# A change to a kernel

A Trainium2 kernel in Tile. Each change is traced through the code before it is run; then its result is given, and at the end why.

## The inputs

From the reference program:

~~~python
D_MODEL = 1024
BATCH = 1
SEQ = 256
DEPTH = 2
CTX_LEN = 256
GRID_W = 64
BLOCK = 128
HEAD_DIM = 64
ROPE_THETA = 10000.0
EPS = 1e-6
ML_HEADS = 4
ML_DIM = 128
ML_WIDTH = ML_HEADS * ML_DIM
WIN_Q_HEADS = 8
WIN_KV_HEADS = 2
WINDOW = 128
WIN_WIDTH = WIN_Q_HEADS * HEAD_DIM
WIN_KV_WIDTH = WIN_KV_HEADS * HEAD_DIM
GLB_Q_HEADS = 8
GLB_KV_HEADS = 2
GLB_WIDTH = GLB_Q_HEADS * HEAD_DIM
GLB_KV_WIDTH = GLB_KV_HEADS * HEAD_DIM
N_BRANCH = 3
BRANCH_WIDTH = 512
D_FF = ((8 * D_MODEL + 3 * 256 - 1) // (3 * 256)) * 256
SPLITS = (ML_WIDTH, ML_WIDTH, ML_WIDTH, ML_WIDTH, 2 * ML_HEADS, 2 * ML_HEADS,
          WIN_WIDTH, WIN_KV_WIDTH, WIN_KV_WIDTH,
          GLB_WIDTH, GLB_KV_WIDTH, GLB_KV_WIDTH,
          N_BRANCH * D_MODEL)
D_IN = sum(SPLITS)
ML_F_OFF = 4 * ML_WIDTH + 2 * ML_HEADS
kernel_name = 'hybrid_mlstm_swa_axial_gqa_dit'
_drawn_inputs = setup_inputs
def setup_inputs(seed: int = 0) -> dict:
    key = jax.random.key(seed)
    ks = jax.random.split(key, 24)
    f32 = jnp.float32
    def lin(k, shape, fan_in):
        return jax.random.normal(k, shape, f32) * fan_in ** -0.5
    def gain(k, shape):
        return 1.0 + 0.05 * jax.random.normal(k, shape, f32)
    b_in = 0.02 * jax.random.normal(ks[8], (DEPTH, D_IN), f32)
    f_bias = 3.0 + 3.0 * jax.random.uniform(ks[9], (DEPTH, 2 * ML_HEADS), f32)
    b_in = b_in.at[:, ML_F_OFF:ML_F_OFF + 2 * ML_HEADS].set(f_bias)
    return {
        'x': jax.random.normal(ks[0], (BATCH, SEQ, D_MODEL), f32),
        'c': jax.random.normal(ks[1], (BATCH, D_MODEL), f32),
        'ctx': jax.random.normal(ks[2], (BATCH, CTX_LEN, D_MODEL), f32),
        'c_ctx': jax.random.normal(ks[3], (D_MODEL,), f32),
        'w_mod': lin(ks[4], (DEPTH, D_MODEL, 6 * D_MODEL), D_MODEL),
        'b_mod': 0.02 * jax.random.normal(ks[5], (DEPTH, 6 * D_MODEL), f32),
        'norm1_g': gain(ks[6], (DEPTH, D_MODEL)),
        'w_in': lin(ks[7], (DEPTH, D_MODEL, D_IN), D_MODEL),
        'b_in': b_in,
        'ml_norm_g': gain(ks[10], (DEPTH, ML_HEADS, ML_DIM)),
        'win_sink': jax.random.normal(ks[11], (DEPTH, WIN_Q_HEADS), f32),
        'qn_g': gain(ks[12], (DEPTH, HEAD_DIM)),
        'kn_g': gain(ks[13], (DEPTH, HEAD_DIM)),
        'w_br': lin(ks[14], (DEPTH, N_BRANCH, BRANCH_WIDTH, D_MODEL), BRANCH_WIDTH),
        'w_o': lin(ks[15], (DEPTH, D_MODEL, D_MODEL), D_MODEL),
        'norm2_g': gain(ks[16], (DEPTH, D_MODEL)),
        'w_ff1': lin(ks[17], (DEPTH, D_MODEL, D_FF), D_MODEL),
        'w_ff3': lin(ks[18], (DEPTH, D_MODEL, D_FF), D_MODEL),
        'w_ff2': lin(ks[19], (DEPTH, D_FF, D_MODEL), D_FF),
        'final_g': gain(ks[20], (D_MODEL,)),
    }
def setup_inputs(seed=0):
    import zlib
    import numpy as np
    out = dict(_drawn_inputs(seed))
    spreads = {}
    factors = {'ml_norm_g': 4.197, 'win_sink': 8.0, 'qn_g': 8.0, 'kn_g': 8.0}
    for name, (base, spread) in spreads.items():
        noise = np.random.default_rng([zlib.crc32(name.encode()), seed]).standard_normal(out[name].shape)
        drawn = base * np.exp(spread * noise) if base else spread * noise
        out[name] = jnp.asarray(drawn.astype(out[name].dtype))
    for name, factor in factors.items():
        out[name] = (out[name] * factor).astype(out[name].dtype)
    return out
~~~

## The kernel

This version passes the check below. Parts that the changes do not touch are left out, as marked.

~~~python
from contextlib import ExitStack, nullcontext
import numpy as np
import concourse.bacc as bacc
import concourse.bass as bass
import concourse.tile as tile
from concourse import mybir
from concourse.bass_utils import run_bass_kernel_spmd
F32 = mybir.dt.float32
F32R = mybir.dt.float32r
AF = mybir.ActivationFunctionType
ALU = mybir.AluOpType
I32 = mybir.dt.int32
BF16 = mybir.dt.bfloat16
PSUM = bass.MemoryType.PSUM
AHEAD = 2
RS_MAGIC, RS_B, RS_C = float(0x5F1FFFF9), 2.38924456, 0.703952253
RS_K = 0.5 * RS_C
D = 1024
SEQ = 256
CTX = 256
T = SEQ + CTX
DEPTH = 2
NKB = 8
HD = 64
EPS = 1e-6
WINDOW = 128
GRID_W = 64
NH = 4
DFF = 2816
NFF = DFF // 128
THIRDS = ((0, 8), (8, 8), (16, 6))
NEG = -1.0e30
B_Q, B_K, B_V, B_O = 0, 4, 8, 12
B_WQ, B_WK, B_WV = 16, 20, 21
B_GQ, B_GK, B_GV = 22, 26, 27
B_G = 28
NW_IN = 52
B_IF = NW_IN
NB_IN = NW_IN + 1
C_ID, C_ONE, C_BD, C_MOD, C_COS, C_SIN = 0, 128, 129, 131, 133, 389
C_MA, C_MB, C_SUM, C_STRIP, C_IFS = 645, 773, 901, 965, 1028
NCST = 1156
P_BIN = 0
P_BMOD = P_BIN + 2 * NB_IN
P_N1 = P_BMOD + 2 * 48
P_N2 = P_N1 + 16
P_FG = P_N2 + 16
P_MLG = P_FG + 8
P_QN = P_MLG + 8
P_KN = P_QN + 2
P_SINK = P_KN + 2
P_C = P_SINK + 16
NSP = P_C + 16
LATE = {2: 4, 5: 4}
MOD1 = 12
LATE0 = 8
EARLY = (1, 2, 3, 4, 5, 5, 5, 5)
WARM = (30, 10, 0, 0, 0, 0, 0, 0, 0)
FFN_MODS, OUT_MODS = 2, 6
URGENT = 50
MSB = ((2, 3), (0, 1))
class Blank:
    def __getattr__(self, _):
        return self
    def __call__(self, *args, **kwargs):
        return self
    def __getitem__(self, _):
        return self
class Net:
    def __init__(self, nc, tc, es, io, out, plan=None):
        self.nc, self.tc, self.io, self.out = nc, tc, io, out
        self.n = 0
        self.plan, self.used, self.sent, self.ready, self.ahead = plan, [], 0, {}, 0
        pool = lambda name, bufs, **kw: es.enter_context(tc.tile_pool(name=name, bufs=bufs, **kw))
        self.cp = pool("cp", 1)
        self.pools = {
            "wraw": pool("wraw", 5), "wlo": pool("wlo", 8), "whi": pool("whi", 8),
            "hx": pool("hx", 16), "m": pool("m", 9), "y": pool("y", 16), "wk": pool("wk", 5), "pt": pool("pt", 4),
            "q": pool("q", 19), "n": pool("n", 3), "g": pool("g", 2), "h": pool("h", 6),
            "sm": pool("sm", 12), "sn": pool("sn", 6), "sc": pool("sc", 8),
        }
        for name, bufs in (("mm", 3), ("s", 2), ("tr", 2), ("acc", 1)):
            self.pools[name] = pool(name, bufs, space=PSUM)
        self.cst = self.cp.tile([128, NCST], F32, name="cst")
        self.sp = self.cp.tile([128, NSP], F32, name="sp")
        self.X = self.cp.tile([128, NKB, T], F32, name="X")
        self.hb = self.cp.tile([128, 2, NW_IN - B_O], F32, name="hb")
        self.b1 = self.cp.tile([128, 8], F32, name="b1")
        self.gk = self.cp.tile([128, 52], F32, name="gk")
        self.gqb = self.cp.tile([128, 8], F32, name="gqb")
        self.hmg = self.cp.tile([128, 8], F32, name="hmg")
        self.nsk = self.cp.tile([128, 16], F32, name="nsk")
        self.sel = self.cp.tile([128, 64], F32R, name="sel")
        self.sel2 = self.cp.tile([128, 8], F32R, name="sel2")
        self.dup = self.cp.tile([128, 48], F32, name="dup")
        self.low = self.cp.tile([128, 1], F32, name="low")
        self.ident = self.cst[:, C_ID:C_ID + 128]
        self.ones = self.cst[:, C_ONE:C_ONE + 1]
        self.bd = self.cst[:, C_BD:C_BD + 2]
        self.cos = self.cst[:, C_COS:C_COS + 256]
        self.sin = self.cst[:, C_SIN:C_SIN + 256]
    def t(self, tag, shape, dt=F32):
        self.n += 1
        return self.pools[tag].tile(shape, dt, tag=tag, name=f"{tag}{self.n}")
    def big(self, tag, dt=F32):
        return self.t(tag, [128, 512], dt)
    def mm(self, out, a, b, start, stop):
        self.nc.tensor.matmul(out, a, b, start=start, stop=stop)
    def mm3(self, out, ah, al, bh, bl, start, stop):
        self.mm(out, ah, bh, start, False)
        self.mm(out, ah, bl, False, False)
        self.mm(out, al, bh, False, stop)
    def split_weights(self, hi, lo, raw, src):
        self.nc.sync.dma_start(raw, src)
        self.split(hi, lo, raw)
    def weights(self, name, idx, kb=8, width=128):
        key = (name, idx, kb, width)
        self.used.append(key)
        if self.plan is None:
            return [(self.nc, self.nc)] * (kb * 128 // width)
        while self.sent < min(len(self.plan), len(self.used) + self.ahead):
            k = self.plan[self.sent]
            self.ready[k] = self.fetch(*k)
            self.sent += 1
        return self.ready.pop(key)
    def fetch(self, name, idx, kb, width):
        n = kb * 128
        w = []
        for c in range(0, n, 512):
            m = min(512, n - c)
            raw, hi, lo = self.big("wraw"), self.big("whi", F32R), self.big("wlo", F32R)
            self.split_weights(hi[:, :m], lo[:, :m], raw[:, :m], self.io[name][idx][:, c:c + m])
            w += [(hi[:, k:k + width], lo[:, k:k + width]) for k in range(0, m, width)]
        return w
    def weights_halves(self, name, idx, tag):
        w = []
        for c in range(2):
            raw = self.big("pt")
            hi = self.big(tag, F32R)
            lo = self.big(tag, F32R)
            self.split_weights(hi, lo, raw, self.io[name][idx][:, 512 * c:512 * c + 512])
            w += [(hi[:, 128 * k:128 * k + 128], lo[:, 128 * k:128 * k + 128]) for k in range(4)]
        return w
    def gemm(self, ps, w, xs, c0, c1, koff=0):
        for k, (xh, xl) in enumerate(xs):
            hi, lo = w[koff + k]
            self.mm3(ps[:, :c1 - c0], hi, lo, xh[:, c0:c1], xl[:, c0:c1], k == 0, k == len(xs) - 1)
    def gemms(self, pss, ws, xs, c0, c1):
        for k, (xh, xl) in enumerate(xs):
            for ps, w in zip(pss, ws):
                self.mm3(ps[:, :c1 - c0], w[k][0], w[k][1], xh[:, c0:c1], xl[:, c0:c1], k == 0, k == len(xs) - 1)
    def split(self, hi, lo, x):
        nc = self.nc
        nc.scalar.activation(out=hi, in_=x, func=AF.Copy)
        return nc.vector.tensor_tensor(out=lo, in0=x, in1=hi.bitcast(F32), op=ALU.subtract)
    def rms_columns(self, parts, n, inv, cols, nc_):
        nc = self.nc
        nt = n // 128
        w = nt * nc_
        pa = self.big("tr")
        for b in range(nt):
            for i, p in enumerate(parts):
                self.mm(pa[:, b * nc_:b * nc_ + nc_], p[:, 128 * b:128 * b + 128], cols, i == 0, i == len(parts) - 1)
        return self.rsqrt(pa[:, :w], inv, *[self.t("sn", [128, 8])[:, :w] for _ in range(3)])
    def rsqrt(self, x, inv, ms, y, t):
        nc = self.nc
        nc.vector.tensor_scalar(out=ms, in0=x, scalar1=inv, scalar2=EPS, op0=ALU.mult, op1=ALU.add)
        nc.vector.tensor_scalar(out=y.bitcast(I32), in0=ms.bitcast(I32), scalar1=-0.5, scalar2=RS_MAGIC,
                                op0=ALU.mult, op1=ALU.add)
        nc.vector.tensor_tensor(out=t, in0=ms, in1=y, op=ALU.mult)
        nc.vector.tensor_tensor(out=t, in0=t, in1=y, op=ALU.mult)
        nc.vector.scalar_tensor_tensor(out=y, in0=t, scalar=-RS_B, in1=y, op0=ALU.add, op1=ALU.mult)
        nc.vector.scalar_tensor_tensor(out=t, in0=ms, scalar=RS_C * RS_C, in1=y, op0=ALU.mult, op1=ALU.mult)
        nc.vector.tensor_tensor(out=t, in0=t, in1=y, op=ALU.mult)
        nc.vector.scalar_tensor_tensor(out=y, in0=t, scalar=-3.0, in1=y, op0=ALU.add, op1=ALU.mult)
        return y
    def inv_rms(self, parts, n, inv, cols, nc_, tag):
        nt = n // 128
        y = self.rms_columns(parts, n, inv, cols, nc_)
        pr = self.big(tag)
        for b in range(nt):
            for g in range(nc_):
                m = 128 // nc_
                self.mm(pr[g * m:g * m + m, 128 * b:128 * b + 128],
                        y[:, b * nc_ + g:b * nc_ + g + 1].to_broadcast([128, m]), self.ident, True, True)
        return pr[:, :n]
    def setup(self):
# ... lines 188 to 209 left out
        self.m1 = self.cp.tile([128, 80, 2], F32, name="m1")
        self.m2 = self.cp.tile([128, 48, 2], F32, name="m2")
        late = [self.m1[:, 8 * i:8 * i + 8, :] for i in range(10)]
        self.mod = [[self.cp.tile([128, 8, 2], F32, name=f"mod{i}") for i in range(2)] + late[:4], late[4:]]
    def mod_rows(self, g):
# ... lines 215 to 224 left out
        mr = self.t("h", [128, 256])
        nc.scalar.activation(out=mr, in_=pm[:, :256], func=AF.Copy)
        self.pending.append((g, mr, self.sel_out[:, 4 * g:4 * g + 4]))
    def mod_finish(self, keep=0):
        while len(self.pending) > keep:
            self.mod_columns(*self.pending.pop(0))
    def mod_dve_start(self):
        self.cb = [[self.big("q") for _ in range(2)] for _ in range(2)]
        for v in range(2):
            for c in range(2):
                t = self.cb[v][c]
                self.nc.sync.dma_start(t, self.io["cc"][v:v + 1, 512 * c:512 * c + 512].to_broadcast([128, 512]))
                self.nc.scalar.activation(out=t, in_=t, func=AF.Silu)
    def mod_dve(self, blk):
        nc = self.nc
        for c in range(2):
            raw = self.big("q")
            nc.sync.dma_start(raw, self.io["w_mod1"][blk][:, 512 * c:512 * c + 512])
            junk = self.t("h", [128, 512], BF16)
            sums = (self.m1[:, blk], self.m2[:, blk if blk < 32 else blk - 32])
            for v in range(2):
                nc.vector.scalar_tensor_tensor(out=junk if v == 0 else raw, in0=raw, scalar=1.0, in1=self.cb[v][c],
                                               op0=ALU.mult, op1=ALU.mult, accum_out=sums[c][:, v:v + 1])
# ... lines 248 to 263 left out
    def urgent(self, k):
        return nullcontext() if self.plan is None else self.tc.high_priority(k)
    def after(self, ins):
        return nullcontext() if self.plan is None else self.tc.issue_after(getattr(ins, "ins", ins))
    def mod_upto(self, end):
        for blk in range(self.mods, end):
            self.mod_dve(blk)
            if blk + 1 in (24, 32, 80):
                self.mod_dve_end({24: 0, 32: 24, 80: 32}[blk + 1], blk + 1)
        self.mods = max(self.mods, end)
    def mod_columns(self, g, mr, pt):
        nc = self.nc
        for c in range(2):
            self.mm(pt[:, 2 * c:2 * c + 2], mr[:, 128 * c:128 * c + 128], self.cst[:, C_MOD:C_MOD + 2], True, True)
        nc.vector.tensor_scalar(out=self.mod[0][0][:, g, :], in0=pt[:, 0:2],
                                scalar1=self.sp[:, P_BMOD + g:P_BMOD + g + 1], scalar2=None, op0=ALU.add)
        nc.vector.tensor_scalar(out=self.mod[0][1][:, g, :], in0=pt[:, 2:4], scalar1=self.b1[:, g:g + 1],
                                scalar2=self.gk[:, g:g + 1], op0=ALU.add, op1=ALU.mult)
    def sumsq(self, parts, j, c0, c1, on_dve=False):
        nc = self.nc
        n = c1 - c0
# ... lines 285 to 292 left out
        else:
            parts.append(sq)
    def stream_rstd(self, parts, n, tag="acc"):
        return self.inv_rms(parts, n, 1.0 / D, self.ones, 1, tag)
    def new_hx(self):
        return [(self.big("hx", F32R), self.big("hx", F32R)) for _ in range(NKB)]
    def make_hx(self, hx, l, sh, sc, j, c0, c1, r, roff):
        nc = self.nc
        u = self.t("h", [128, 256])[:, :c1 - c0] if c1 - c0 <= SEQ else self.big("wk")
        nc.vector.tensor_tensor(out=u, in0=self.X[:, j, c0:c1], in1=r[:, c0 - roff:c1 - roff], op=ALU.mult)
        self.modulate(hx, l, sh, sc, j, c0, c1, u)
        return u
    def modulate(self, hx, l, sh, sc, j, c0, c1, u):
        for v, (a, b) in enumerate(((0, SEQ), (SEQ, T))):
            a, b = max(a, c0), min(b, c1)
            if a < b:
                self.nc.scalar.activation(out=u[:, a - c0:b - c0], in_=u[:, a - c0:b - c0], func=AF.Identity,
                                               scale=self.mod[l][sc][:, j, v:v + 1], bias=self.mod[l][sh][:, j, v:v + 1])
        self.split(hx[j][0][:, c0:c1], hx[j][1][:, c0:c1], u)
    def bias(self, l, blk):
        c = P_BIN + l * NB_IN + blk
        return self.sp[:, c:c + 1]
    def hbias(self, l, blk):
        return self.hb[:, l, blk - B_O:blk - B_O + 1]
    def proj(self, l, blk, hx, c0, c1, w=None, tag="mm"):
        w = w or self.weights("w_in", l * NW_IN + blk)
        ps = self.big(tag)
        self.gemm(ps, w, hx, c0, c1)
        return ps[:, :c1 - c0]
    def proj_f(self, l, blk, hx, n, tag, func=AF.Identity, w=None, ps=None):
        if ps is None:
            ps = self.proj(l, blk, hx, 0, n)
        o = self.big(tag)
        if func == AF.Tanh:
            self.nc.scalar.activation(out=o[:, :n], in_=ps[:, :n], func=func, scale=0.5, bias=self.hbias(l, blk))
        else:
            self.nc.scalar.activation(out=o[:, :n], in_=ps[:, :n], func=func, bias=self.bias(l, blk))
        return o
    def proj_v(self, l, hx):
# ... lines 332 to 341 left out
        for ps in pss:
            v.append(self.big("y"))
            self.nc.vector.tensor_tensor(out=v[-1], in0=ps, in1=bias, op=ALU.add)
        return v
    def proj_values(self, l, hx):
# ... lines 347 to 358 left out
        for ps in pss:
            v.append(self.big("q"))
            self.nc.vector.tensor_tensor(out=v[-1].rearrange("p (c k) -> p c k", c=2),
                                         in0=ps.rearrange("p (c k) -> p c k", c=2),
                                         in1=bias.rearrange("p (c k) -> p c k", c=1).to_broadcast([128, 2, 256]),
                                         op=ALU.add)
        return v
    def rope(self, f):
        nc = self.nc
        rot = self.t("h", [128, 256])
        nc.vector.stream_shuffle(out=rot, in_=f, mask=[(k + 16) % 32 for k in range(32)])
        nc.gpsimd.tensor_tensor(out=f, in0=f, in1=self.cos, op=ALU.mult)
        nc.vector.tensor_tensor(out=rot, in0=rot, in1=self.sin, op=ALU.mult)
        nc.vector.tensor_tensor(out=f, in0=f, in1=rot, op=ALU.add)
    def proj_qk(self, l, blk, hx, n, gain, keys=False):
        return self.finish_qk(*self.start_qk(l, blk, hx, n, gain, keys))
    def start_qk(self, l, blk, hx, n, gain, keys=False):
        nc = self.nc
        ps = self.proj(l, blk, hx, 0, n)
        f = self.big("n")
        sq = None
        if gain is None or keys:
            nc.scalar.activation(out=f[:, :n], in_=ps, func=AF.Identity, bias=self.bias(l, blk))
        else:
            c = 4 * l + blk - B_GQ
            nc.scalar.activation(out=f[:, :n], in_=ps, func=AF.Identity, scale=gain, bias=self.gqb[:, c:c + 1])
        if gain is not None:
            sq = self.big("n")
            nc.scalar.activation(out=sq[:, :n], in_=ps, func=AF.Square, bias=self.bias(l, blk))
        return f, sq, n, gain, keys
    def finish_qk(self, f, sq, n, gain, keys):
        nc = self.nc
        hi = self.big("q", F32R)
        lo = self.big("q", F32R)
        scales = None
        if gain is not None and keys:
            r = self.inv_rms([sq[:, :n]], n, 1.0 / HD, self.bd, 2, "tr")
            nc.vector.scalar_tensor_tensor(out=f[:, :n], in0=f[:, :n], scalar=gain, in1=r, op0=ALU.mult, op1=ALU.mult)
        elif gain is not None:
            y = self.rms_columns([sq[:, :n]], n, 1.0 / HD, self.bd, 2)
            scales = []
            for x in (-0.125, 0.125):
                scales.append(self.t("sc", [128, 8]))
                nc.vector.tensor_scalar(out=scales[-1][:, :n // 64], in0=y, scalar1=x, scalar2=None, op0=ALU.mult)
        self.rope(f[:, :SEQ])
        f, a, b = f[:, :n], hi[:, :n], lo[:, :n]
        if not keys:
            for g, x in enumerate((a, b)):
                own, other = slice(64 * g, 64 * g + 64), slice(64 - 64 * g, 128 - 64 * g)
                nc.scalar.activation(out=x[own], in_=f[own], func=AF.Copy)
                nc.vector.tensor_tensor(out=x[other], in0=f[own], in1=x[own].bitcast(F32), op=ALU.subtract)
            return hi, lo, scales
        k2 = self.big("q", F32R)
        c = k2[:, :n]
        for g, x in enumerate((a, b)):
            own = slice(64 * g, 64 * g + 64)
            for to in (0, 64):
                nc.scalar.activation(out=x[to:to + 64], in_=f[own], func=AF.Copy)
            nc.vector.tensor_tensor(out=c[own], in0=f[own], in1=x[own].bitcast(F32), op=ALU.subtract)
        return hi, lo, k2
    def gate_weights(self, l):
        w = self.t("h", [128, 256])
        self.nc.sync.dma_start(w, self.io["w_if"][l])
        return w
    def gate_part(self, ps, w, k, x):
        r = 32 * (k % 4)
        self.mm(ps[r:r + 32], w[:, 32 * k:32 * k + 32], x, k < 4, k >= 4)
    def gate_sum(self, ps):
        sb = self.big("pt")
        self.nc.scalar.activation(out=sb, in_=ps, func=AF.Copy)
        out = self.big("tr")
        self.mm(out, self.cst[:, C_IFS:C_IFS + 128], sb, True, True)
        return out
    def gate_rows(self, l, ps):
        nc = self.nc
        g = self.bias(l, B_IF)
        ig, fg, e = [self.big("pt")[:64] for _ in range(3)]
        nc.scalar.activation(out=ig, in_=ps[:64], func=AF.Identity, bias=g[:64])
        nc.vector.tensor_scalar(out=fg, in0=ps[64:128], scalar1=g[64:128], scalar2=None, op0=ALU.add)
        nc.vector.scalar_tensor_tensor(out=e, in0=fg, scalar=-1.0, in1=fg, op0=ALU.mult, op1=ALU.max)
        nc.scalar.activation(out=e, in_=e, func=AF.Exp, scale=-1.0)
        nc.scalar.activation(out=e, in_=e, func=AF.Ln, bias=1.0)
        nc.vector.scalar_tensor_tensor(out=fg, in0=fg, scalar=0.0, in1=e, op0=ALU.min, op1=ALU.subtract)
        bc = self.big("pt")[:64]
        one = self.ones.to_broadcast([128, T])
        def scan(out, a, b, op0, op1, first):
            fa, ra = slice(SEQ, T), slice(0, SEQ)
            for lo, rev in ((0, False), (32, True)):
                p = slice(lo, lo + 32)
                if not rev:
                    nc.vector.tensor_tensor_scan(out=out[p, fa], data0=a[p, fa], data1=b[p, fa], initial=first,
                                                 op0=op0, op1=op1)
                    nc.vector.tensor_tensor_scan(out=out[p, ra], data0=a[p, ra], data1=b[p, ra],
                                                 initial=out[p, T - 1:T], op0=op0, op1=op1)
                else:
                    nc.vector.tensor_tensor_scan(out=out[p, T - 1:SEQ - 1:-1], data0=a[p, T - 1:SEQ - 1:-1],
                                                 data1=b[p, T - 1:SEQ - 1:-1], initial=first, op0=op0, op1=op1)
                    nc.vector.tensor_tensor_scan(out=out[p, SEQ - 1::-1], data0=a[p, SEQ - 1::-1],
                                                 data1=b[p, SEQ - 1::-1], initial=out[p, SEQ:SEQ + 1],
                                                 op0=op0, op1=op1)
        scan(bc, fg, one, ALU.add, ALU.min, 0.0)
        mx = self.big("pt")[:64]
        nc.vector.tensor_tensor(out=ig, in0=ig, in1=bc, op=ALU.subtract)
        scan(mx, ig, ig, ALU.max, ALU.max, 0.0)
        nc.vector.tensor_tensor(out=bc, in0=bc, in1=mx, op=ALU.add)
        nc.scalar.activation(out=bc, in_=bc, func=AF.Exp, scale=-1.0)
        return ig, mx, bc
    def gate_finish(self, ig, mx, bc):
        nc = self.nc
        pt = self.big("tr")
        for b in range(4):
            nc.tensor.transpose(pt[:, 64 * b:64 * b + 64], ig[:, 128 * b:128 * b + 128], self.ident[:64, :64])
        ut = self.t("h", [128, 256])
        nc.vector.tensor_copy(ut, pt[:, :256])
        return ut, self.stack_rows(mx, T), bc
    def stack_rows(self, rows, n):
        o = self.big("pt", F32R)
        self.nc.scalar.activation(out=o[:64, :n], in_=rows[:, :n], func=AF.Copy)
        self.nc.vector.tensor_tensor(out=o[64:, :n], in0=rows[:, :n], in1=o[:64, :n].bitcast(F32), op=ALU.subtract)
        return o
    def rep(self, rows, d, h, n, tag="tr"):
        ps = self.big(tag)
        self.mm(ps[:, :n], self.sel[:, 32 * d + h:32 * d + h + 1].to_broadcast([128, 128]), rows[:, :n], True, True)
        return ps
    def mlstm_weights(self, h, n, rows):
        nc = self.nc
        ut, mx, _ = rows
# ... lines 486 to 509 left out
    def mlstm_scores(self, n, half, q, k, wt):
        for sb in MSB[half]:
            s = self.big("s")
            top = n if sb >= 2 else SEQ
            self.mm(s[:, :top], k[:, 128 * sb:128 * sb + 128], q[:, :top], True, True)
            for d in range(2):
                w, lo, hi = wt[d, sb]
                self.nc.vector.scalar_tensor_tensor(out=w[:, lo:hi], in0=s[:, lo:hi], scalar=128.0 ** -0.5,
                                                    in1=w[:, lo:hi], op0=ALU.mult, op1=ALU.mult)
    def mlstm_values(self, h, n, half, v, wt, num, den):
        parts = []
        for d in range(2):
            for i, sb in enumerate(MSB[half][::1 - 2 * d]):
# ... lines 523 to 526 left out
                for a, b in pieces:
                    self.mm(num[d][:, a:b], v[sb][:, 128 * h:128 * h + 128], w[:, a:b], i + half == 0, i + half == 2)
                    parts.append((d, sb, w, a, b))
        for d, sb, w, a, b in parts:
            r, c = 4 * d + h, 32 * (2 * (sb % 2) + d)
            self.mm(den[c:c + 32, a:b], self.cst[:, C_STRIP + 31 - r:C_STRIP + 63 - r], w[:, a:b],
                    False, h == NH - 1 and half == 1)
    def mlstm_heads(self, n, q, k, v, rows, den, other):
        nums, prev = [], None
        for h in range(NH + 1):
            for half in range(2):
                if h < NH:
                    if half == 0:
                        wt = self.mlstm_weights(h, n, rows)
                    self.mlstm_scores(n, half, q[h], k[h], wt)
                if prev is not None:
                    g, ghalf, gwt = prev
                    if ghalf == 0:
                        num = [self.big("acc"), self.big("tr")]
                    self.mlstm_values(g, n, ghalf, v, gwt, num, den)
                    if ghalf == 1:
                        nums.append([self.big("y") for _ in range(2)])
                        for d in range(2):
                            self.nc.scalar.activation(out=nums[g][d][:, :n], in_=num[d][:, :n], func=AF.Copy)
                        other(g)
                prev = (h, half, wt) if h < NH else None
        return nums
    def mlstm_den(self, n, den, rows):
        nc = self.nc
        ds = self.big("pt")
        nc.scalar.activation(out=ds[:, :n], in_=den[:, :n], func=AF.Copy)
        ps = self.big("tr")
        self.mm(ps[:64, :n], self.cst[:, C_SUM:C_SUM + 64], ds[:, :n], True, True)
        r = self.big("pt")[:64]
        nc.vector.scalar_tensor_tensor(out=r[:, :n], in0=ps[:64, :n], scalar=-1.0, in1=rows[2][:, :n],
                                       op0=ALU.mult, op1=ALU.max)
        nc.vector.tensor_tensor(out=r[:, :n], in0=ps[:64, :n], in1=r[:, :n], op=ALU.max)
        nc.vector.reciprocal(out=r[:, :n], in_=r[:, :n])
        return self.stack_rows(r, n)
    def mlstm_sum(self, h, n, nums, r, sums):
        nc = self.nc
        a, b = [x[:, :n] for x in nums]
        for d, x in ((0, a), (1, b)):
            ps = self.rep(r, d, h, n)
            nc.vector.tensor_tensor(out=x, in0=x, in1=ps[:, :n], op=ALU.mult)
        nc.vector.tensor_tensor(out=a, in0=a, in1=b, op=ALU.add)
        nc.scalar.activation(out=b, in_=a, func=AF.Square)
        for t in range(n // SEQ):
            c = 32 * (2 * t + h // 2)
            self.mm(sums[c:c + 32, :SEQ], self.dup[:, 15 - h % 2:47 - h % 2], b[:, SEQ * t:SEQ * t + SEQ],
                    h % 2 == 0, h % 2 == 1)
    def mlstm_rstd(self, n, sums):
        nc = self.nc
        m = 64 * (n // SEQ)
        ms, y, t = [self.t("h", [128, 256])[:m] for _ in range(3)]
        self.rsqrt(sums[:m, :SEQ], 1.0 / 128, ms, y, t)
        o = self.t("h", [128, 256], F32R)[:m]
        nc.vector.tensor_copy(o, y)
        nc.vector.scalar_tensor_tensor(out=o, in0=o.bitcast(F32), scalar=self.low[:m], in1=y, op0=ALU.mult, op1=ALU.add)
        return o
    def mlstm_out(self, l, h, n, num, rs, to):
        nc = self.nc
        a = num[:, :n]
        nc.vector.scalar_tensor_tensor(out=a, in0=to[:, :n], scalar=1.0, in1=a, op0=ALU.add, op1=ALU.mult)
        ps = self.big("tr")
        m = 64 * (n // SEQ)
        for t in range(n // SEQ):
            c = 2 * (2 * t + h // 2) + h % 2
            self.mm(ps[:, SEQ * t:SEQ * t + SEQ], self.sel2[:m, c:c + 1].to_broadcast([m, 128]), rs, True, True)
        nc.vector.scalar_tensor_tensor(out=a, in0=a, scalar=self.hmg[:, 4 * l + h:4 * l + h + 1], in1=ps[:, :n],
                                       op0=ALU.mult, op1=ALU.mult)
        hi = self.big("y", F32R)
        lo = self.big("y", F32R)
        self.split(hi[:, :n], lo[:, :n], a)
        return hi, lo
    def scores(self, l, pair, q, k, ctx, window, qb):
        nc = self.nc
        k0 = SEQ if ctx else 0
        nk = T - k0
        qs = slice(k0 + 128 * qb, k0 + 128 * qb + 128)
        ps = []
        for g in range(2):
            ks = slice(64 * g, 64 * g + 64)
            head = 4 * g + pair
            s = self.big("s")
            self.mm(s[:, :nk], q[g][:, qs], k[g][:, k0:T], True, False)
            self.mm(s[:, :nk], q[g][ks, qs], k[2][ks, k0:T], False, True)
            if window and not ctx:
                a, m = (128, C_MA) if qb == 0 else (0, C_MB)
                nc.vector.tensor_tensor(out=s[:, a:a + 128], in0=s[:, a:a + 128], in1=self.cst[:, m:m + 128],
                                        op=ALU.add)
            p = self.big("wk")
            nm = self.t("sm", [128, 1])
            ls = self.t("sm", [128, 1])
            sk = self.nsk[:, 8 * l + head:8 * l + head + 1] if window else 3.0e38
            neg, pos = -0.125, 0.125
            if q[2] is not None:
                c = 2 * (k0 // 128 + qb) + g
                neg, pos = [x[:, c:c + 1] for x in q[2]]
            nc.vector.tensor_scalar(out=p[:, :nk], in0=s[:, :nk], scalar1=neg, scalar2=sk, op0=ALU.mult,
                                    op1=ALU.min, accum_out=nm)
            nc.scalar.activation(out=p[:, :nk], in_=s[:, :nk], func=AF.Exp, scale=pos, bias=nm, accum_out=ls)
            if window:
                se = self.t("sm", [128, 1])
                nc.scalar.activation(out=se, in_=self.sp[:, P_SINK + 8 * l + head:P_SINK + 8 * l + head + 1],
                                     func=AF.Exp, bias=nm)
                nc.vector.tensor_tensor(out=ls, in0=ls, in1=se, op=ALU.add)
            nc.vector.reciprocal(out=ls, in_=ls)
            nc.vector.tensor_scalar(out=p[:, :nk], in0=p[:, :nk], scalar1=ls, scalar2=None, op0=ALU.mult)
            ps.append(p)
        return ps
    def transposed(self, ps, ctx):
        nk = SEQ if ctx else T
        nb = nk // 128
        pts = []
        for p in ps:
            pt = self.big("tr")
            for b in range(nb):
                self.nc.tensor.transpose(pt[:, 128 * b:128 * b + 128], p[:, 128 * b:128 * b + 128], self.ident)
            pts.append(self.big("pt"))
            self.nc.scalar.activation(out=pts[-1][:, :nk], in_=pt[:, :nk], func=AF.Copy)
        return pts
    def values(self, pts, v, window, ctx, qb, acc):
        k0 = SEQ if ctx else 0
        nb = (T - k0) // 128
        for b in range(nb):
            vb = k0 // 128 + b
            c = 256 * (vb % 2) + (0 if window else 128)
            for g in range(2):
                self.mm(acc[64 * g:64 * g + 64, 128 * qb:128 * qb + 128],
                        v[vb // 2][:, c + 64 * g:c + 64 * g + 64],
                        pts[g][:, 128 * b:128 * b + 128], b == 0, b == nb - 1)
    def attention(self, l, heads, n, ys, fill):
        nc = self.nc
        units = [(i, ctx, qb) for i in range(len(heads)) for ctx in ((False, True) if n == T else (False,))
                 for qb in range(2)]
        acc = None
        prev = None
        done = 0
        for u in range(len(units) + 1):
            cur = None
            if u < len(units):
                i, ctx, qb = units[u]
                pair, q, k, v, window = heads[i]()
                with self.urgent(URGENT):
                    cur = (self.scores(l, pair, q, k, ctx, window, qb), (v, window), ctx, qb, i)
            if prev is not None:
                pts = self.transposed(prev[0], prev[2])
            while done < len(fill) and done * len(units) < len(fill) * (u + 1):
                fill[done]()
                done += 1
            if prev is not None:
                _, v, ctx, qb, i = prev
                if qb == 0:
                    acc = self.big("acc")
                self.values(pts, *v, ctx, qb, acc)
                if qb == 1:
                    if ctx is False:
                        ys[i] = (self.big("y", F32R), self.big("y", F32R))
                    hi, lo = ys[i]
                    c = slice(SEQ, T) if ctx else slice(0, SEQ)
                    nc.scalar.activation(out=hi[:, c], in_=acc[:, :SEQ], func=AF.Copy)
                    nc.vector.tensor_tensor(out=lo[:, c], in0=acc[:, :SEQ], in1=hi[:, c].bitcast(F32), op=ALU.subtract)
            prev = cur
    def gate(self, l, i, j, hx, n):
        g = self.big("g")
        ps = self.proj(l, B_G + 8 * i + j, hx, 0, n)
        self.nc.scalar.activation(out=g[:, :n], in_=ps, func=AF.Tanh, scale=0.5, bias=self.hbias(l, B_G + 8 * i + j))
        return g
    def merge(self, l, i, j, g, ys, n, macc, wbr):
        nc = self.nc
        z = self.big("mm")
        self.gemm(z, wbr, ys, 0, n, koff=4 * (j % 2))
        m = macc[:, :n]
        if i == 0:
            nc.vector.scalar_tensor_tensor(out=m, in0=g[:, :n], scalar=1.0, in1=z[:, :n], op0=ALU.add, op1=ALU.mult)
        else:
            nc.vector.scalar_tensor_tensor(out=g[:, :n], in0=g[:, :n], scalar=1.0, in1=z[:, :n], op0=ALU.add,
                                           op1=ALU.mult)
            nc.vector.tensor_tensor(out=m, in0=m, in1=g[:, :n], op=ALU.add)
    def residual(self, l, which, j, ps, c0, c1):
        nc = self.nc
        for v, (a, b) in enumerate(((0, SEQ), (SEQ, T))):
            a, b = max(a, c0), min(b, c1)
            if a < b:
                nc.vector.scalar_tensor_tensor(out=self.X[:, j, a:b], in0=ps[:, a - c0:b - c0],
                                               scalar=self.mod[l][which][:, j, v:v + 1], in1=self.X[:, j, a:b],
                                               op0=ALU.mult, op1=ALU.add)
    def out_proj(self, l, name, idx, xs, n, which, norm, block=None):
        parts = [[], []]
        late = []
        spans = ((0, SEQ), (SEQ, T)) if n == T else ((0, SEQ),)
        pair = n < T and which == 5
        if pair:
            w2 = [self.weights(name, idx + j, len(xs)) for j in range(2)]
            ps2 = [self.big("mm") for _ in range(2)]
            self.gemms(ps2, w2, xs, 0, n)
        for j in range(8):
            w = None if pair and j < 2 else self.weights(name, idx + j, len(xs))
            if j < (LATE[which] if norm else LATE0) or n < T:
                if w is None:
                    ps = ps2[j]
                else:
                    ps = self.big("mm")
                    self.gemm(ps, w, xs, 0, n)
                self.residual(l, which, j, ps, 0, n)
                if l == 0 and which == 5 and not norm and j < OUT_MODS:
                    self.mod_upto(min(80, self.mods + 1))
                if norm:
# ... lines 736 to 739 left out
            else:
                late.append((j, w))
        for s, (a, b) in enumerate(spans):
            for j, w in late:
# ... lines 744 to 750 left out
    def scaled_hx(self, hx, l, j):
        nc = self.nc
        x, sc, sh = self.X[:, j, :SEQ], self.mod[l][4][:, j, 0:1], self.mod[l][3][:, j, :]
        hi, lo = hx[j]
        nc.scalar.activation(out=hi[:, :SEQ], in_=x, func=AF.Copy, scale=sc)
        nc.vector.scalar_tensor_tensor(out=lo[:, :SEQ], in0=x, scalar=sc, in1=hi[:, :SEQ].bitcast(F32), op0=ALU.mult,
                                       op1=ALU.subtract)
        self.split(hi[:, SEQ:SEQ + 2], lo[:, SEQ:SEQ + 2], sh)
    def ffn_gate_scaled(self, p1, p3, hi, lo, rs):
        nc = self.nc
        s, b = self.big("wk"), self.t("sc", [128, 8])
        for i, ps in enumerate((p1, p3)):
            nc.vector.tensor_tensor(out=s[:, SEQ * i:SEQ * i + SEQ], in0=ps[:, :SEQ], in1=rs, op=ALU.mult)
            nc.scalar.activation(out=b[:, i:i + 1], in_=ps[:, SEQ:SEQ + 1], func=AF.Copy)
        u, w = s[:, :SEQ], s[:, SEQ:]
        nc.scalar.activation(out=u, in_=u, func=AF.Silu, bias=b[:, 0:1])
        nc.vector.scalar_tensor_tensor(out=u, in0=w, scalar=b[:, 1:2], in1=u, op0=ALU.add, op1=ALU.mult)
        return self.split(hi[:, :SEQ], lo[:, :SEQ], u)
    def ffn_gate(self, p1, p3, hi, lo, a, b):
        nc = self.nc
        s = self.big("wk")[:, :b - a]
        nc.scalar.activation(out=s, in_=p1[:, :b - a], func=AF.Silu)
        nc.vector.tensor_tensor(out=s, in0=s, in1=p3[:, :b - a], op=ALU.mult)
        return self.split(hi[:, a:b], lo[:, a:b], s)
    def ffn(self, l, hx, n, norm, rs):
        nc = self.nc
        for third, (m0, nm) in enumerate(THIRDS):
            gs = []
            for m in range(m0, m0 + nm):
# ... lines 780 to 788 left out
                for a, b in (((0, SEQ), (SEQ, n)) if m == 0 and n == T else ((0, n if n == T else SEQ + 2),)):
                    pss = [self.big(tags[i]) for i in range(len(ws))]
                    first = 3 if m == 0 else 0
                    self.gemms(pss[:first], ws[:first], hx, a, b)
                    for ps, w in zip(pss[first:], ws[first:]):
                        self.gemm(ps, w, hx, a, b)
                    for i, (hi, lo) in enumerate(outs):
# ... lines 796 to 804 left out
    def layer(self, l, hx, n, first, gates):
# ... lines 806 to 811 left out
        else:
# ... lines 813 to 815 left out
            q = [self.proj_f(l, B_Q + h, hx, n, "m", ps=pss[h]) for h in range(3)]
            q.append(self.proj_f(l, B_Q + 3, hx, n, "m"))
            to = [self.proj_f(l, B_O + h, hx, n, "y", AF.Tanh) for h in range(NH)]
            rows = self.gate_rows(l, self.gate_sum(gates))
            k = []
        late = lambda i: self.mod_upto(-(-MOD1 * i // 11)) if first is not None else None
        for h in range(len(k), NH):
            k.append(self.proj_f(l, B_K + h, hx, T, "m"))
            late(h)
        v = self.proj_v(l, hx)
        for h in range(NH):
            late(4 + h)
        if first is not None:
            to = []
            for h in range(NH):
                to.append(self.proj_f(l, B_O + h, hx, n, "y", AF.Tanh))
                late(8 + h)
        rows = self.gate_finish(*rows)
        den = self.big("mm")
        self.mm(den[:, :n], self.cst[:, C_STRIP:C_STRIP + 1].to_broadcast([128, 128]), self.cst[:, :n], True, False)
        wq = []
        def other(h):
            if h >= 2:
                wq.append(self.proj_qk(l, B_WQ + h - 2, hx, n, None))
        nums = self.mlstm_heads(n, q, k, v, rows, den, other)
        r = self.mlstm_den(n, den, rows)
        sums = self.big("acc")
        for h in range(NH):
            self.mlstm_sum(h, n, nums[h], r, sums)
            if h < 2:
                wq.append(self.proj_qk(l, B_WQ + h + 2, hx, n, None))
            elif h == 2:
                wk = self.proj_qk(l, B_WK, hx, T, None, True)
        rs = self.mlstm_rstd(n, sums)
        wv = self.proj_values(l, hx)
        ya = [self.mlstm_out(l, h, n, nums[h][0], rs, to[h]) for h in range(NH)]
        macc = [None] * 8
        yb, yc, gq = [None] * 4, [None] * 4, [None] * 4
        st = {}
        def merge_items(i, j, ys):
            def first():
                st[j] = self.gate(l, i, j, hx, n)
            def second():
                if j % 2 == 0:
                    st["w"] = self.weights("w_br", (l * 3 + i) * 4 + j // 2)
                if i == 0:
                    macc[j] = self.big("m")
                self.merge(l, i, j, st[j], ys, n, macc[j], st["w"])
            return [first, second]
        def take_gk():
            st["gk"] = self.proj_qk(l, B_GK, hx, T, self.gk[:, 50 + l:51 + l], True)
        def take_gq(p):
            def first():
                st["q"] = self.start_qk(l, B_GQ + p, hx, n, self.gk[:, 48 + l:49 + l])
            def second():
                gq[p] = self.finish_qk(*st["q"])
            return first, second
        fill = []
        for p in range(4):
            gq1, gq2 = take_gq(p)
            fill += merge_items(0, 2 * p, ya)
            if p == 0:
                fill.append(take_gk)
            fill.append(gq1)
            a, b = merge_items(0, 2 * p + 1, ya)
            fill += [a, gq2, b]
        heads = [lambda p=p: (p, wq[p], wk, wv, True) for p in range(4)]
        self.attention(l, heads, n, yb, fill)
        fill = [f for j in range(8) for f in merge_items(1, j, yb)]
        heads = [lambda p=p: (p, gq[p], st["gk"], wv, False) for p in range(4)]
        self.attention(l, heads, n, yc, fill)
        mg = []
        for j in range(8):
# ... lines 889 to 891 left out
            if l == 0:
                if j == 0:
                    self.mod_dve_start()
                self.mod_upto(MOD1 + -(-(24 - MOD1) * (j + 1) // 8))
            mg.append((self.big("y", F32R), self.big("m", F32R)))
            self.split(mg[j][0][:, :n], mg[j][1][:, :n], macc[j][:, :n])
        hx2 = self.new_hx()
        rs2 = []
        def norm2(s, parts):
            a, b = ((0, SEQ), (SEQ, T))[s]
            rs = self.stream_rstd(parts, b - a)
            if n < T:
                rs2.append(self.big("pt")[:, :SEQ])
                nc.scalar.activation(out=rs2[0], in_=rs, func=AF.Copy)
                return
            for j in range(8):
                self.make_hx(hx2, l, 3, 4, j, a, b, rs, a)
# ... lines 909 to 928 left out
    def run(self):
# ... lines 930 to 932 left out
        for j in range(4):
            nc.sync.dma_start(self.X[:, 2 * j:2 * j + 2, :], self.io["x4"][j])
        self.sel_out = self.big("acc")
        zero = self.t("pt", [128, 512], BF16)
        nc.vector.memset(zero, 0.0)
        warm = self.big("mm")
        def keep_warm(n):
            for i in range(n):
                self.mm(warm, zero[:, :128], zero, True, True)
        keep_warm(WARM[0])
        self.mod_rows(0)
# ... lines 944 to 951 left out
        for g in range(8):
            for m in range(len(ws), min(5, EARLY[g])):
                if m < 4:
                    ws.append(self.weights("w_in", blocks[m]))
                else:
                    ws.append(self.weights_halves("w_in", blocks[m], "q"))
            keep_warm(WARM[g + 1])
            us.append(self.big("m"))
            nc.vector.tensor_tensor(out=us[g], in0=self.X[:, g, :], in1=rs, op=ALU.mult)
            self.modulate(hx, 0, 0, 1, g, 0, T, us[g])
# ... lines 962 to 977 left out
        nc.vector.tensor_reduce(out=self.low, in_=ident[:, :, 16:32], axis=mybir.AxisListType.XY, op=ALU.add,
                                negate=True)
        nc.vector.memset(self.dup, 0.0)
        for c in (15, 31):
# ... lines 982 to 985 left out
def blocks_of(w):
    k, m = w.shape
    return w.reshape(k // 128, 128, m // 128, 128).transpose(2, 1, 0, 3).reshape(m // 128, 128, k)
def pair_perm():
    idx = []
    for p in range(4):
        idx += list(range(64 * p, 64 * p + 64)) + list(range(64 * (p + 4), 64 * (p + 4) + 64))
    return np.array(idx)
def shape_constants():
# ... lines 995 to 1023 left out
    return c
def pack(x, c, ctx, c_ctx, w_mod, b_mod, norm1_g, w_in, b_in, ml_norm_g, win_sink, qn_g, kn_g,
         w_br, w_o, norm2_g, w_ff1, w_ff3, w_ff2, final_g):
    f = np.float32
    o = {}
    xt = np.concatenate([x[0], ctx[0]], 0).T.reshape(4, 2, 128, T)
    o["x4"] = np.ascontiguousarray(xt.transpose(0, 2, 1, 3))
    o["cst"] = shape_constants()
# ... lines 1032 to 1037 left out
        def put(b0, w, b):
            win[l, b0:b0 + w.shape[1] // 128] = blocks_of(w)
            bins[l, b0:b0 + w.shape[1] // 128] = b.reshape(-1, 128)
# ... lines 1041 to 1062 left out
    for l in range(DEPTH):
        for i in range(3):
            w = w_br[l, i] if i == 0 else w_br[l, i][perm]
            wbr.append(blocks_of(w).reshape(4, 2, 128, 512).transpose(0, 2, 1, 3).reshape(4, 128, 1024))
    o["w_br"] = np.concatenate(wbr)
    o["w_o"] = np.concatenate([blocks_of(w_o[l]) for l in range(DEPTH)])
# ... lines 1069 to 1095 left out
def build(arrays):
    nc = bacc.Bacc("TRN2", target_bir_lowering=False, num_devices=1, dynamic_dma_scratch_size=1024)
    io = {k: nc.dram_tensor(k, a.shape, F32, kind="ExternalInput").ap() for k, a in arrays.items()}
    out = nc.dram_tensor("out", (D, SEQ), F32, kind="ExternalOutput").ap()
    dry = Net(Blank(), Blank(), Blank(), Blank(), Blank())
    dry.run()
    with tile.TileContext(nc) as tc:
        with ExitStack() as es:
            Net(nc, tc, es, io, out, dry.used).run()
    return nc
def kernel(**inputs):
    arrays = pack(**{k: np.asarray(v) for k, v in inputs.items()})
    nc = build(arrays)
    r = run_bass_kernel_spmd(nc, [arrays], core_ids=[0])
    return np.ascontiguousarray(r.results[0]["out"].T).reshape(1, SEQ, D)
~~~

## The check

Each version is built for the chip and then run in the instruction-level simulator with its race detector on. The run must end, and the outputs must be finite and agree with the reference within bounds. A version can fail by a data race, a semaphore race, a deadlock, NaN or inf, wrong values, a read of memory that it has not written, or a refusal by the build. The simulator fills memory that was never written with NaN and refuses most reads of bytes that still belong to an earlier tile. Tile gives a tile its slot at its first write; tiles of one tag take their slots in the order in which the code first writes them, while other ready work may be reordered; a deadlock over slots is found when the kernel is built. The race detector takes semaphore waits and drains, with what follows from them, as order. Queue order serves between TensorE's matmuls and transposes, except in the row-tile case below; on another engine it does not order a compute instruction's write after an earlier compute instruction's read, whatever the distance. It also counts as data races, when nothing orders them, two engines on one PSUM bank and 32-partition quadrant, reads included; two matmuls from different row tiles of one tiling mode into one bank and quadrant; and two Pool instructions in which different Q7 cores both read or both write the same 16 partitions, the cores being counted from each operand's start partition. A wait on an engine's compute instruction covers its earlier compute instructions. Most reads of SBUF or PSUM bytes last written under another tensor's name are refused, padding included.

## Change 1, to the kernel above

~~~diff
--- before.py
+++ after.py
@@ -76,7 +76,7 @@
         self.pools = {
             "wraw": pool("wraw", 5), "wlo": pool("wlo", 8), "whi": pool("whi", 8),
             "hx": pool("hx", 16), "m": pool("m", 9), "y": pool("y", 16), "wk": pool("wk", 5), "pt": pool("pt", 4),
-            "q": pool("q", 19), "n": pool("n", 3), "g": pool("g", 2), "h": pool("h", 6),
+            "q": pool("q", 15), "pv": pool("pv", 2), "n": pool("n", 3), "g": pool("g", 2), "h": pool("h", 6),
             "sm": pool("sm", 12), "sn": pool("sn", 6), "sc": pool("sc", 8),
         }
         for name, bufs in (("mm", 3), ("s", 2), ("tr", 2), ("acc", 1)):
@@ -408,14 +408,14 @@
                 nc.scalar.activation(out=x[own], in_=f[own], func=AF.Copy)
                 nc.vector.tensor_tensor(out=x[other], in0=f[own], in1=x[own].bitcast(F32), op=ALU.subtract)
             return hi, lo, scales
-        k2 = self.big("q", F32R)
-        c = k2[:, :n]
+        lows = [self.big("q", F32R) for _ in range(2)]
         for g, x in enumerate((a, b)):
             own = slice(64 * g, 64 * g + 64)
             for to in (0, 64):
                 nc.scalar.activation(out=x[to:to + 64], in_=f[own], func=AF.Copy)
-            nc.vector.tensor_tensor(out=c[own], in0=f[own], in1=x[own].bitcast(F32), op=ALU.subtract)
-        return hi, lo, k2
+                nc.vector.tensor_tensor(out=lows[g][to:to + 64, :n], in0=f[own], in1=x[own].bitcast(F32),
+                                        op=ALU.subtract)
+        return hi, lo, *lows
     def gate_weights(self, l):
         w = self.t("h", [128, 256])
         self.nc.sync.dma_start(w, self.io["w_if"][l])
@@ -606,11 +606,10 @@
         qs = slice(k0 + 128 * qb, k0 + 128 * qb + 128)
         ps = []
         for g in range(2):
-            ks = slice(64 * g, 64 * g + 64)
             head = 4 * g + pair
             s = self.big("s")
             self.mm(s[:, :nk], q[g][:, qs], k[g][:, k0:T], True, False)
-            self.mm(s[:, :nk], q[g][ks, qs], k[2][ks, k0:T], False, True)
+            self.mm(s[:, :nk], q[g][:, qs], k[2 + g][:, k0:T], False, True)
             if window and not ctx:
                 a, m = (128, C_MA) if qb == 0 else (0, C_MB)
                 nc.vector.tensor_tensor(out=s[:, a:a + 128], in0=s[:, a:a + 128], in1=self.cst[:, m:m + 128],
@@ -635,32 +634,28 @@
             nc.vector.tensor_scalar(out=p[:, :nk], in0=p[:, :nk], scalar1=ls, scalar2=None, op0=ALU.mult)
             ps.append(p)
         return ps
-    def transposed(self, ps, ctx):
-        nk = SEQ if ctx else T
-        nb = nk // 128
-        pts = []
-        for p in ps:
+    def transposed(self, ps, ctx, qb, pts):
+        nb = (SEQ if ctx else T) // 128
+        for p, to in zip(ps, pts):
             pt = self.big("tr")
             for b in range(nb):
                 self.nc.tensor.transpose(pt[:, 128 * b:128 * b + 128], p[:, 128 * b:128 * b + 128], self.ident)
-            pts.append(self.big("pt"))
-            self.nc.scalar.activation(out=pts[-1][:, :nk], in_=pt[:, :nk], func=AF.Copy)
-        return pts
-    def values(self, pts, v, window, ctx, qb, acc):
+            self.nc.scalar.activation(
+                out=to.rearrange("p (b q) -> p b q", q=SEQ)[:, :nb, 128 * qb:128 * qb + 128],
+                in_=pt[:, :128 * nb].rearrange("p (b q) -> p b q", q=128), func=AF.Copy)
+    def values(self, pts, v, window, ctx, acc):
         k0 = SEQ if ctx else 0
         nb = (T - k0) // 128
         for b in range(nb):
             vb = k0 // 128 + b
             c = 256 * (vb % 2) + (0 if window else 128)
             for g in range(2):
-                self.mm(acc[64 * g:64 * g + 64, 128 * qb:128 * qb + 128],
-                        v[vb // 2][:, c + 64 * g:c + 64 * g + 64],
-                        pts[g][:, 128 * b:128 * b + 128], b == 0, b == nb - 1)
+                self.mm(acc[64 * g:64 * g + 64, :SEQ], v[vb // 2][:, c + 64 * g:c + 64 * g + 64],
+                        pts[g][:, SEQ * b:SEQ * b + SEQ], b == 0, b == nb - 1)
     def attention(self, l, heads, n, ys, fill):
         nc = self.nc
         units = [(i, ctx, qb) for i in range(len(heads)) for ctx in ((False, True) if n == T else (False,))
                  for qb in range(2)]
-        acc = None
         prev = None
         done = 0
         for u in range(len(units) + 1):
@@ -671,16 +666,17 @@
                 with self.urgent(URGENT):
                     cur = (self.scores(l, pair, q, k, ctx, window, qb), (v, window), ctx, qb, i)
             if prev is not None:
-                pts = self.transposed(prev[0], prev[2])
+                if prev[3] == 0:
+                    pts = [self.t("pv", [128, 4 * SEQ]) for _ in range(2)]
+                self.transposed(prev[0], prev[2], prev[3], pts)
             while done < len(fill) and done * len(units) < len(fill) * (u + 1):
                 fill[done]()
                 done += 1
             if prev is not None:
                 _, v, ctx, qb, i = prev
-                if qb == 0:
+                if qb == 1:
                     acc = self.big("acc")
-                self.values(pts, *v, ctx, qb, acc)
-                if qb == 1:
+                    self.values(pts, *v, ctx, acc)
                     if ctx is False:
                         ys[i] = (self.big("y", F32R), self.big("y", F32R))
                     hi, lo = ys[i]
~~~

### Trace

1. The diff, hunk by hunk.
 - Pools: tag "q" goes from 19 to 15 slots of 2 KiB; new tag "pv" has 2 slots, used at `[128, 4 * SEQ]` F32, 4 KiB per partition.
 - `finish_qk`, keys branch: one `k2` is replaced by two "q" tiles `lows[0]`, `lows[1]`; the subtract moves inside `for to in (0, 64)`, and the return has four tiles.
 - `scores`: the second matmul contracts over 128 partitions against `k[2 + g]` instead of over 64 against `k[2]`.
 - `transposed`: writes 128-column pieces into `pts` at stride SEQ, for one `qb`.
 - `values`: one matmul of 256 columns per block and group into `acc[64*g:64*g+64, :SEQ]`.
 - `attention`: "pv" tiles are made at qb == 0; `acc` and `values` move to qb == 1.

2. Space. Before: 19 × 2048 = 38912 bytes. After: 15 × 2048 + 2 × 4096 = 30720 + 8192 = 38912. The sum does not change.

3. Slots of "q" in window attention. Held at its start: `wq` 4 × 2 = 8, `wk` 4, `wv` 2 (index `v[vb // 2]`, vb up to 3; its body is partly left out) = 14, so one is free. `take_gk` needs 4 and each `finish_qk` for gq 2. Can this close a cycle? With n = T there are 16 units and 25 fill items, run while `done * 16 < 25 * (u + 1)`.
 - gk is item 2, at u = 1. Three of its tiles get the free slot and the two of `wq[0]` (last read by unit 3); the fourth needs `wq[1]`, last read by unit 7.
 - Until then gk's `f` holds one of 3 "n" slots and gq0's `f` another. gq1's start (item 9, u = 5) gets `f`, but its `sq` is held, so the "tr" tile `pa` of its finish (item 11, u = 7) is held too, and the later "tr" tiles behind it.
 - Unit 7's scores come before that fill. Their last "wk" tile, p15, takes the slot of p10, freed by the transposes of unit 5, written at u = 6. So unit 7 runs, `wq[1]` goes free, and gk finishes.

4. The same for the later trips. gq0's second tile needs `wq[2]` (unit 11); gq2's finish is item 17, u = 10, after the transposes of unit 9 that free p18 for p23. gq1's second tile needs `wq[3]` (unit 15); gq3's finish is item 23, u = 14, after the transposes of unit 13 that free p26 for p31. In layer 1 (8 units) the finishes of gq1, gq2 and gq3 fall at u = 3, 5 and 7, each after the scores that free the needed slot. On the printed lines the chain always advances.

5. Keys branch of `finish_qk`, by hand. The lines in the inner loop are
 `nc.scalar.activation(out=x[to:to + 64], in_=f[own], func=AF.Copy)`
 `nc.vector.tensor_tensor(out=lows[g][to:to + 64, :n], in0=f[own], in1=x[own].bitcast(F32), op=ALU.subtract)`.
 - g = 0, x = `hi`, own = 0:64. to = 0: `hi[0:64]` is written, then `hi[0:64]` is read and `lows[0][0:64]` written. to = 64: `hi[64:128]` is written, `hi[0:64]` read again, `lows[0][64:128]` written. Every read has its write before it.
 - g = 1, x = `lo`, own = 64:128. to = 0: the activation writes `lo[0:64]`. The subtract then reads `lo[64:128]`. to = 64: only now is `lo[64:128]` written.

6. Question: does anything else write `lo[64:128]` before that read? `lo = self.big("q", F32R)` is a fresh tile; `a, b = hi[:, :n], lo[:, :n]` are views of it; the non-keys branch that fills both halves returns earlier under `if not keys`. Between creation and the subtract, `lo`'s only write is the one to partitions 0:64. The old code ran the subtract after both trips of `to`, so both halves had been written. Now the read is earlier in program order than its producer. Tile's dependency for the later write is a write after this read, so waits cannot turn the order round: the subtract reads first on every schedule.

7. What those bytes hold. `lo` gets its slot at its first write, to `lo[0:64]`. Partitions 64:128 of the slot then hold either nothing ever written, or bytes of an earlier "q" tile. `weights_halves(..., "q")` in `run` and the `wq` tiles have used the tag before the first key call, `wk = self.proj_qk(l, B_WK, hx, T, None, True)` in layer 0, so leftovers are likely, though which slot is taken is not shown. In either case this is a read of bytes that `lo` has not written.

8. Legality of that subtract: both inputs start at partition 64, hence in one quadrant; the Trainium skill warns on VectorE only of two SBUF inputs starting in different quadrants. The output start at 0 is not an input. The operands are legal, so the build has nothing here to refuse.

9. `scores`. `q[g]` holds rounded q in its own half and the remainder in the other; `lows[g]` is meant to hold the key remainder in both halves. The 128-row product therefore adds remainder times remainder, a tiny correct term. The shapes [128,128] by [128,nk] agree, and both matmuls write the same 128 partitions of one bank.

10. `transposed` and `values`. With nb = 4, `to` viewed as b × 256 gets columns 128·qb..+128 of each block; qb 0 and 1 together fill 1024. With ctx, nb = 2, and 512 columns are filled and read by `pts[g][:, SEQ * b:SEQ * b + SEQ]`, b = 0, 1. Nothing unwritten is read. The PSUM source is 512 columns, one bank.

11. `acc`: groups g = 0 and 1 write partitions 0:64 and 64:128, different quadrants. The skill's PSUM page gives the zero region as bank × quadrants written, so the two interleaved groups do not clear each other's bits. The previous two `qb` groups are now one, of 256 columns.

12. "pv": two tiles per pair of units, last read by `values` at qb = 1, before the next pair's first copy in the code. Two slots only serialise this.

13. Weighing. Space, slots, PSUM groups and strided copies close. Step 6 stands: the first key block of layer 0, at g = 1 and to = 0, reads 64 partitions of `lo` before they are written, whatever the schedule. The forecast is a refused read of unwritten or earlier-tile bytes, met before any output could show NaN or wrong values.

Verdict before the run: it reads memory that it has not written, or goes out of bounds (chance of passing: 3 in 100).

### Result

The version read memory that it had not written, or went out of bounds.

~~~text
RuntimeError: Attempt to read data for sbuf tensor q432_1882 (id: 377) accessed memory that's potentially conflicting with
  - q288_1306 (line 104, 
~~~

## Trying a fix

Steps 5 to 7 found this. The tile read, `q432_1882`, is likely `lo`, and the earlier tile on its bytes is `q288_1306` (line 104); the message is cut there. Both activations must precede either subtract; reading `x[to:to + 64]` instead would start the inputs in different quadrants.

~~~diff
--- before.py
+++ after.py
@@ -414,4 +414,5 @@
             for to in (0, 64):
                 nc.scalar.activation(out=x[to:to + 64], in_=f[own], func=AF.Copy)
+            for to in (0, 64):
                 nc.vector.tensor_tensor(out=lows[g][to:to + 64, :n], in0=f[own], in1=x[own].bitcast(F32),
                                         op=ALU.subtract)
~~~

Both halves of `x` are now written before either subtract reads `x[own]`, for g = 0 and g = 1, and both halves of each `lows[g]` are still filled. The space total and the number of tiles stay. First writes of "q" keep the order hi, lows[0], lo, lows[1]. The main risk is one that the first fault hid; a slot deadlock with 15 "q" tiles is not one of these, since the build has already passed once with this order. Chance of passing: 91 in 100.

The patched version passed the check.

The run confirms that the reordered subtracts pass the check, which also builds with 15 "q" slots. Only the place of the subtracts differs, and by the code the one read that this moves behind its write is that of `lo[64:128]` at g = 1, to = 0, so the tile in the message was `lo`; the patched version was not run on a chip. The patch cures the fault and gives up no part of the change. "Both activations must precede either subtract" is too strong: `hi[0:64]` is already written at g = 0, to = 0. Taking the own half first in the `to` loop is another place to mend.

## Why change 1 failed

The rule comes from the stated check: most reads of bytes that still belong to an earlier tile are refused, and this subtract's read was one of them. Before the change the subtract stood after the whole `to` loop, so both halves of `x` were written by then.

By the code a chip would be harmed (not run): `lows[1][0:64]` would be `f` minus foreign bytes, and the second score matmul uses it. It meets there the remainder of q in `q[1][0:64]`, so the size of the error depends on that remainder and on the foreign bytes; `lows[1][64:128]` is computed after `lo[64:128]` is written and would be right.

The trace in hindsight. The forecast was right, and by the real cause. Step 5 decided it, running g = 1, to = 0 by hand; step 6 closed off any other writer of `lo[64:128]`. The recounts hold: 38912 bytes both ways, 14 held "q" slots, 25 fill items, and the placements at u = 1, 5, 7, 10 and 14.

Step 7 left open whether the bytes were unwritten or an earlier tile's; the message settles that as another "q" tile. Step 13 names the first key block of layer 0, which the message does not confirm. Step 3 leaned on the partly left-out `proj_values`. The patched version passed with the same 15 "q" slots, so the slot chain of steps 3 and 4 builds.

To carry over. When a statement is moved into a loop that fills a tile half by half, check for each trip, and for each value of the outer index, that the half it reads has been written by then; one outer value may be safe while another is not.
